# A change to a kernel

A Trainium2 kernel in raw Bass. Each change is traced through the code before it is run; then its result is given, and at the end why.

## The inputs

From the reference program:

~~~python
D_MODEL = 1024
BATCH = 1
SEQ = 512
DEPTH = 2
DEC_BATCH = 8
DEC_SEQ = 4
PAST_LEN = 2048
PAGE_SIZE = 128
N_HEADS = 8
N_KV_HEADS = 2
HEAD_DIM = D_MODEL // N_HEADS
KV_GROUP = N_HEADS // N_KV_HEADS
ROT_DIM = HEAD_DIM // 4
IDX_HEADS = 8
IDX_DIM = 64
IDX_ROT = IDX_DIM // 4
TOPK_MAX = 256
CONV_CH = D_MODEL
CONV_W = 3
D_FF = 4 * D_MODEL
N_META = 16
ROPE_THETA = 500000.0
QBLK = 128
LN_EPS = 1e-5
ALPHA = (2 * DEPTH) ** 0.25
BETA = (8 * DEPTH) ** -0.25
Q_W = N_HEADS * HEAD_DIM
KV_W = N_KV_HEADS * HEAD_DIM
IQ_W = IDX_HEADS * IDX_DIM
SPLITS = (Q_W, KV_W, KV_W, IQ_W, IDX_DIM, IDX_HEADS, CONV_CH, CONV_CH, CONV_CH, D_MODEL, D_MODEL)
P_TOTAL = Q_W + 2 * KV_W + IQ_W + IDX_DIM + IDX_HEADS + 3 * CONV_CH + 2 * D_MODEL
kernel_name = 'dsa_shortconv_gated_hybrid_step'
_drawn_inputs = setup_inputs
def setup_inputs(seed: int = 0) -> dict:
    key = jax.random.key(seed)
    ks = jax.random.split(key, 24)
    n_pages = PAST_LEN // PAGE_SIZE
    n_pool = (DEC_BATCH * n_pages * 5) // 4
    f32 = jnp.float32
    nrm = lambda k, s: jax.random.normal(k, s, f32)
    perm = jax.random.permutation(ks[0], n_pool)[:DEC_BATCH * n_pages]
    return {
        'x_prompt': nrm(ks[1], (BATCH, SEQ, D_MODEL)),
        'x_sample': nrm(ks[2], (DEC_BATCH, DEC_SEQ, D_MODEL)),
        'cache_k': nrm(ks[3], (DEPTH, n_pool, PAGE_SIZE, N_KV_HEADS, HEAD_DIM)),
        'cache_v': nrm(ks[4], (DEPTH, n_pool, PAGE_SIZE, N_KV_HEADS, HEAD_DIM)),
        'cache_idx_k': nrm(ks[5], (DEPTH, n_pool, PAGE_SIZE, IDX_DIM)),
        'state_conv': nrm(ks[6], (DEPTH, DEC_BATCH, CONV_W - 1, CONV_CH)),
        'page_table': perm.reshape(DEC_BATCH, n_pages).astype(jnp.int32),
        'meta_tokens': nrm(ks[7], (N_META, D_MODEL)),
        'w_in': nrm(ks[8], (DEPTH, D_MODEL, P_TOTAL)) * D_MODEL ** -0.5,
        'conv_w': nrm(ks[9], (DEPTH, CONV_W, CONV_CH)) * CONV_W ** -0.5,
        'w_attn_out': nrm(ks[10], (DEPTH, Q_W, D_MODEL)) * Q_W ** -0.5,
        'w_conv_out': nrm(ks[11], (DEPTH, CONV_CH, D_MODEL)) * CONV_CH ** -0.5,
        'w_o': nrm(ks[12], (DEPTH, D_MODEL, D_MODEL)) * (D_MODEL ** -0.5 * BETA),
        'ln1_g': 1.0 + 0.02 * nrm(ks[13], (DEPTH, D_MODEL)),
        'ln1_b': 0.02 * nrm(ks[14], (DEPTH, D_MODEL)),
        'w_up': nrm(ks[15], (DEPTH, D_MODEL, D_FF)) * D_MODEL ** -0.5,
        'w_down': nrm(ks[16], (DEPTH, D_FF, D_MODEL)) * (D_FF ** -0.5 * BETA),
        'ln2_g': 1.0 + 0.02 * nrm(ks[17], (DEPTH, D_MODEL)),
        'ln2_b': 0.02 * nrm(ks[18], (DEPTH, D_MODEL)),
    }
def setup_inputs(seed=0):
    import zlib
    import numpy as np
    out = dict(_drawn_inputs(seed))
    spreads = {}
    factors = {}
    for name, (base, spread) in spreads.items():
        noise = np.random.default_rng([zlib.crc32(name.encode()), seed]).standard_normal(out[name].shape)
        drawn = base * np.exp(spread * noise) if base else spread * noise
        out[name] = __import__('jax').numpy.asarray(drawn.astype(out[name].dtype))
    for name, factor in factors.items():
        out[name] = (out[name] * factor).astype(out[name].dtype)
    return out
~~~

## The kernel

This version passes the check below. Parts that the changes do not touch are left out, as marked.

~~~python
from contextlib import ExitStack, contextmanager
import concourse.bass as bass
from concourse import mybir
F32 = mybir.dt.float32
F32R = mybir.dt.float32r
BF16 = mybir.dt.bfloat16
I32 = mybir.dt.int32
U32 = mybir.dt.uint32
ACT = mybir.ActivationFunctionType
ALU = mybir.AluOpType
AX_X = mybir.AxisListType.X
P = 128
# ... lines 13 to 15 left out
SEQ, N_META = 512, 16
# ... lines 17 to 31 left out
TOPK_P, TOPK_S = SEQ // 4, 256
CW = 3
DFF = 4096
NG = DFF // DM
P_TOTAL = 7240
COL_Q, COL_K, COL_V, COL_QI, COL_KI = 0, 1024, 1280, 1536, 2048
COL_H, COL_BG, COL_CG, COL_GA, COL_GB = 2120, 3144, 4168, 5192, 6216
UE_W = 2 + RP + NB * (2 + NS)
ALPHA = float((2 * DEPTH) ** 0.25)
EPS = 1e-5
SC_HD = float(HD) ** -0.5
SC_WI = float(IH) ** -0.5 * float(ID) ** -0.5
NEG_KEY = -3.0e38
NEG_TAKEN = -3.3e38
NEG_CUT = -3.2e38
NEG_MASK = -1.0e30
TILES = [(0, 128), (128, 128), (256, 128), (384, 128), (512, 16), (528, 32)]
PTILES = TILES[:5]
KW = [min(c + 128, RP) for c, _ in PTILES]
USES = (73, 72)
SLOT_USES = (62, 62, 6, 5, 5, 5)
PAIR_USES = 60
READY, HIDDEN = 56, 38
QH, GA, GATES, CONV, GB, AO, WO, MLP = -1, 0, 1, 4, 5, 6, 7, 8
P1_SLOT, P1_SLOT_USE = (2, 3, 4, 5, 0, 1, 2, 4, 5), (0, 0, 0, 0, 0, 0, 1, 1, 1)
ORDER = (4, 0, 1, 2, 3)
def phase_use(s, ph):
    return (9, 8)[s] + 4 * ph
def slot_use(ph):
    return 5 + 4 * ph
def gate_use(k, hh, i):
    n = 3 * hh + k
    return n % 2, i * 3 + (phase_use(n % 2, GATES) + n // 2)
def gate_slot_use(k, hh, i):
    return i * 3 + (slot_use(GATES) + (3 * hh + k) // 2)
JOBS = ([(0, 0), (0, 1), (0, 4), (0, 2), (0, 3)] + [(c, r) for c in (1, 2, 3) for r in range(4)]
        + [(4, 0), (4, 4), (4, 1), (4, 2), (4, 3)] + [(c, r) for c in (5, 6, 7) for r in range(4)])
ROWS = (P, P, P, P, GRP * 16)
# ... lines 70 to 76 stand in the diff
def gates_done(a, n):
# ... lines 78 to 84 stand in the diff
    return (KW[r] + P - 1) // P
def apart(eng, started):
    eng.sem_inc(started, 1)
class Chain:
    def __init__(self, eng, sem, started):
        self.eng, self.sem, self.started, self.base, self.k = eng, sem, started, 0, 0
    def link(self, ins, alone=False):
        ins.then_inc(self.sem, 1)
        self.k += 1
        self.eng.wait_ge(self.sem, self.base + self.k)
        if alone:
            apart(self.eng, self.started)
    def wait(self, behind=0):
        self.eng.wait_ge(self.sem, self.base + self.k - behind)
        apart(self.eng, self.started)
    def count(self, ins):
        ins.then_inc(self.sem, 1)
        self.k += 1
    @contextmanager
    def fori(self, n, per):
        apart(self.eng, self.started)
        with self.eng.Fori(0, n) as i:
            base, k = self.base, self.k
            self.base, self.k = base + k + i * per, 0
            yield i
            assert self.k == per, (self.k, per)
        self.base, self.k = base, k + n * per
def trunk_program(nc, a):
    with ExitStack() as ctx:
        def sb(name, shape, dt):
            return ctx.enter_context(nc.sbuf_tensor(name, shape, dt))
        def arena(name, nbytes):
            off = (nc.sbuf_base + 31) // 32 * 32
            sb(name, [P, nbytes // 4], F32)
            return off
        def at(name, shape, dt, off):
            return nc.alloc_sbuf_tensor_at(name, shape, dt, offset=off)
# ... lines 122 to 126 left out
        KVB = [[at(f"KVB{s}{b4}", [P, 4, KV_W], F32, o + 4096 * b4) for b4 in range(4)]
               for s, o in enumerate((off_ahh, off_ahl + 1536))]
# ... lines 129 to 131 left out
        IKB = [at(f"IKB{g}", [P, 4, TPP, ID], F32, o) for g, o in enumerate((off_ahh, off_ahl))]
# ... lines 133 to 148 left out
        RELU_P = [at(f"RELU_P{i}", [P, RP], F32, o + 2048 + 2112 * i) for i in range(2)]
        ROPE = at("ROPE", [P, R], F32, o + 2048 + 4224)
        KIT = [at(f"KIT{i}", [P, 512], F32, o + 2048 * (i + 1)) for i in range(4)]
        assert off_bb + 8192 <= o + 2048 + 4224
        KDh = at("KDh", [P, RP], F32R, o + 2048 + 4224 + 4 * R)
        off_u = arena("r_u", 14528)
        RELU_S = [at(f"RELU_S{g}", [P, KEYS_S], F32, o) for g, o in enumerate((off_u, off_ahh))]
        UE = at("UE", [P, UE_W], F32, off_u)
        CY = at("CY", [P, R], F32, off_u + 2336)
        ICOS, ISIN = at("ICOS", [P, R], F32, off_u), at("ISIN", [P, R], F32, off_u + 2240)
        QCOS, QSIN = at("QCOS", [32, R], F32, off_u + 4480), at("QSIN", [32, R], F32, off_u + 6720)
        KI, KD = at("KI", [P, R], F32, off_u + 8960), at("KD", [P, R], F32, off_u + 11200)
        KDl = at("KDl", [P, R], F32R, off_u + 11200)
        QS = at("QS", [P, NB, IH, NS], F32, off_u + 13440)
        PP = [at(f"PP{i}", [P, RP], F32, off_u + 4576 + 2112 * i) for i in range(2)]
        PPT = [at(f"PPT{i}", [P, 512], F32, off_u + 8800 + 2048 * i) for i in range(2)]
        QT = at("QT", [P, KVH, GRP * 16], F32, off_u + 12896)
        BLK = at("BLK", [P, P], F32, off_u + 13408)
        bs = at("bs", [P, 16], F32, off_u + 13920)
        MS = at("MS", [RS, KEYS_S], BF16, off_u)
        QP = at("QP", [P, NB, KVH, HEADS, NS], F32, off_u + 4160)
        KTR = [at(f"KTR{i}", [P, 512], F32, off_u + 6208 + 2048 * i) for i in range(4)]
        MT = [at(f"MT{i}", [P, R], F32, off_u + 2240 * i) for i in range(4)]
        NAT = [at(f"NAT{i}", [P, DM], F32, off_u + 4096 * i) for i in range(3)]
        ST = [sb(f"ST{s}", [P, KC, P], F32) for s in range(2)]
        WH = [sb(f"WH{s}", [P, KC, P], F32R) for s in range(2)]
        WL = [sb(f"WL{s}", [P, KC, P], F32R) for s in range(2)]
        for s, o in ((2, off_bb), (3, off_bb + 8192), (4, off_sg + 8960), (5, off_q + 8960)):
            WH.append(at(f"WH{s}", [P, KC, P], F32R, o))
            WL.append(at(f"WL{s}", [P, KC, P], F32R, o + 4096))
        KT = sb("KT", [P, KVH, R], F32)
        VN = sb("VN", [P, 6, KV_W], F32)
        off_m = arena("r_m", 2 * sum(KW[1:]) + 4 * KEYS_S)
        MP, o = [None], off_m
        for r in range(1, 5):
# ... lines 184 to 190 stand in the diff
        VT = at("VT", [P, KVH, R], F32, off_m)
        PALL = at("PALL", [P, P], F32, off_m + 1024)
        SCN = at("SCN", [P, P], F32, off_m + 2 * 4 * R)
        QIh = [at(f"QIh{c}", [P, RP], F32R, off_m + 8 * R + 4 * P + 4 * RP * c if c < 3 else off_u) for c in range(4)]
        SELF = at("SELF", [RS, 2, P], F32, off_m)
        SQ = at("SQ", [P, KC, RH], F32, off_m)
        off_w = arena("r_w", 6 * (ID + IH) * 4)
        WKN = at("WKN", [P, 6, ID + IH], F32, off_w)
        CSN = at("CSN", [P, 2, P], F32, off_w)
        ident = sb("ident", [P, P], F32)
        identb = sb("identb", [P, P], BF16)
        repb = sb("repb", [16, GRP * 16], BF16)
        caus = sb("caus", [P, P], F32)
        causb = sb("causb", [P, P], BF16)
        ones = sb("ones", [P, P], F32)
        selb = sb("selb", [RS, 2, P], BF16)
        expand = sb("expand", [P, P], F32)
        pick = sb("pick", [P, 2, RS], F32)
        newok = sb("newok", [RS, RS], F32)
        PTT = sb("PTT", [P, 112], F32)
        PL = sb("PL", [P, 56], F32)
        SCT = sb("SCT", [P, P], F32)
        CSO = sb("CSO", [P, 18, KC], F32)
        WIB = sb("WIB", [P, 2, RS], F32)
        PTB = sb("PTB", [P, NB], I32)
        SEG = sb("SEG", [P, 1], F32)
        IDX = sb("IDX", [P, NB], U32)
        IDXH = sb("IDXH", [P, 4, NB], U32)
        top = sb("top", [P, 4, 8], F32)
        st = sb("st", [P, 16], F32)
        stp = sb("stp", [P, 2, 4], F32)
        eps, one = sb("eps", [P, 1], F32), sb("one", [P, 1], F32)
        PS = [ctx.enter_context(nc.psum_tensor(f"PS{s}", [P, 2, 512], F32)) for s in range(2)]
        PB = ctx.enter_context(nc.psum_tensor("PB", [P, 4, 512], F32))
        HALF = [PS[i // 2][:, i % 2, 0:RH] for i in range(4)]
# ... lines 226 to 249 left out
        dve_own = sem("dve_own")
# ... lines 251 to 272 left out
        ct_in, ct_mm, ct_rd, blk_in = sem("ct_in"), sem("ct_mm"), sem("ct_rd"), sem("blk_in")
# ... lines 274 to 297 left out
        def _(sp):
# ... lines 299 to 313 left out
            for l in range(DEPTH):
                for j, n in enumerate(("ln1_g", "ln1_b", "ln2_g", "ln2_b")):
# ... lines 316 to 319 left out
            for l in range(DEPTH):
# ... lines 321 to 335 left out
                with sp.Fori(0, 4) as i:
                    for hh in range(2):
                        for k, col in enumerate((COL_H, COL_CG, COL_BG)):
# ... lines 339 to 365 left out
        def _(pool):
            def rest(s, n, slot):
                pool.wait_ge(hi_done[s], n + 1)
                pool.tensor_tensor(WL[slot][:, :, :], ST[s][:, :, :], WH[slot][:, :, :].bitcast(F32),
                                   ALU.subtract).then_inc(lo_done[s], 1)
# ... lines 371 to 376 left out
            for l in range(DEPTH):
# ... lines 378 to 457 left out
                def column_rests(ph, slots):
                    for t, slot in enumerate(slots):
# ... lines 460 to 467 left out
        def _(pe):
# ... lines 469 to 516 left out
            for t, (c0, n) in enumerate(XT):
# ... lines 518 to 526 left out
            for l in range(DEPTH):
# ... lines 528 to 552 left out
                def column_chunks(ph):
                    at_k = [0]
                    def go(n):
                        for _ in range(n):
# ... lines 557 to 570 left out
                for t, (c0, n) in enumerate(TILES):
# ... lines 572 to 578 left out
                for p in range(16):
# ... lines 580 to 589 left out
                    for k0 in range(0, KW[r], 512):
                        k1 = min(k0 + 512, KW[r])
                        for i, (x, y) in enumerate(((QIh[c], KDh), (QIl[:, c], KDh), (QIh[c], KDl))):
# ... lines 593 to 607 left out
                for t, (c0, n) in enumerate(TILES):
# ... lines 609 to 663 left out
                jobs = l * len(JOBS)
                gate_k = [0]
                def gate_products(n):
                    for _ in range(n):
                        u, k = gate_k[0] // KC, gate_k[0] % KC
                        s = u % 2
                        if k == 0:
                            pe.wait_ge(lo_done[s], use(s, phase_use(s, GATES) + u // 2 + 2))
                            pe.wait_ge(evac_done[s], l * PAIR_USES + slot_use(GATES) + u // 2 + 1)
                        mm = pair_products(PS[s], s, AXh, AXl, k)
                        if k == KC - 1:
                            mm.then_inc(mm_done[s], 1)
                        gate_k[0] += 1
                def p_logits(j):
                    c, r = JOBS[j]
                    n, m = c // GRP, ROWS[r]
                    behind = 0 if r == 4 or j > 0 and JOBS[j - 1][1] == 4 else 1
# ... lines 681 to 688 left out
                        if r == 4:
                            pe.matmul(bank, repb[0:16, :], MP[4][0:16, k0:k1], start=True, stop=False)
                        else:
                            pe.matmul(bank, identb[:, :], (causb if r == 0 else MP[r])[:, k0:k1], start=True, stop=False)
                        mm = pe.matmul(bank, q, KT[:, n, k0:k1], start=False, stop=True)
                    mm.then_inc(lp_mm, 1)
                def p_transposes(j):
                    r = JOBS[j][1]
                    m = ROWS[r]
                    pe.wait_ge(pp_norm, jobs + j + 1)
                    if j > 0:
                        pe.wait_ge(pp_e, jobs + j)
                        apart(pe, started)
                    for kt in range(keys(r)):
                        k1 = min(P, KW[r] - P * kt)
                        tr = pe.transpose(PB[0:k1, 2, m * kt:m * kt + m], PP[j % 2][0:m, P * kt:P * kt + k1],
                                          ident[0:m, 0:m])
                    tr.then_inc(pp_t, 1)
                def p_values(j):
                    c, r = JOBS[j]
                    n, m = c // GRP, ROWS[r]
                    pe.wait_ge(pp_e, jobs + j + 1)
                    apart(pe, started)
                    if j > 0:
                        pe.wait_ge(op_e, jobs + j)
                    if step[0] > 0:
                        pe.wait_ge(ct_rd, l * STEPS + step[0])
                    for kt in range(keys(r)):
                        k1 = min(P, KW[r] - P * kt)
                        mm = pe.matmul(PB[:, 3, 0:m], VN[0:k1, kt, HD * n:HD * n + HD],
                                       PPT[j % 2][0:k1, m * kt:m * kt + m], start=(kt == 0), stop=(kt == keys(r) - 1))
                    mm.then_inc(op_mm, 1)
                step = [0]
                def counts(j):
# ... lines 723 to 729 stand in the diff
                pe.wait_ge(mp_ready, l + 1)
                pe.wait_ge(q_ready, l + 1)
                pe.wait_ge(qst_done, l + 1)
                pe.wait_ge(blk_in, l * 32 + 32)
                p_logits(0)
                gate_products(PRE[1])
                p_logits(1)
                p_transposes(0)
                gate_products(PRE[2])
                for j in range(len(JOBS)):
                    if j + 2 < len(JOBS):
                        p_logits(j + 2)
# ... lines 742 to 756 stand in the diff
                with pe.Fori(0, 4) as i:
                    for s in range(2):
                        unit(s, l * USES[s] + i + phase_use(s, CONV), l * PAIR_USES + i + slot_use(CONV), AHh, AHl,
                             ready=l * READY + 17 if s == 0 else None)
                gb_k = [0]
                def gb_products(n):
                    for _ in range(n):
                        u, k = gb_k[0] // KC, gb_k[0] % KC
                        s = u % 2
                        if k == 0:
                            pe.wait_ge(lo_done[s], l * USES[s] + phase_use(s, GB) + u // 2 + 2)
                            if u == 0:
                                pe.wait_ge(evac_done[0], l * PAIR_USES + slot_use(GB) + 1)
                            else:
                                pe.wait_ge(evac_done[1 - s], l * PAIR_USES + slot_use(GB) + (u - 1) // 2 + 2)
                        mm = pair_products(PS[0], s, AXh, AXl, k)
                        if k == KC - 1:
                            mm.then_inc(mm_done[s], 1)
                        gb_k[0] += 1
                pe.wait_ge(cso_ready, l + 1)
                pe.transpose(PB[:, 0, 0:P], CSO[:, 0:16, :].rearrange("p r c -> p (r c)"), ident[:, :])
                pe.transpose(PB[0:16, 0, P:2 * P], CSO[:, 16:18, :].rearrange("p r c -> p (r c)"),
                             ident[:, :]).then_inc(cso_t, 1)
                gb_products(KC)
                pe.wait_ge(qp_ready, l + 1)
                pe.wait_ge(cso_e, l + 1)
                pe.wait_ge(evac_done[1], l * PAIR_USES + slot_use(GB) + 1)
                new_l = PS[1][:, 0, 0:RS]
                out_s = PB[:, 3, 0:KV_W]
                def o_transposes(g):
                    pe.wait_ge(os_e, l * 2 + g + 1)
                    for n in range(KVH):
                        tr = pe.transpose(PB[:, 3, KV_W + P * n:KV_W + P * n + P], O_S[:, HD * n:HD * n + HD], ident[:, :])
                    tr.then_inc(ot_t, 1)
# ... lines 791 to 884 left out
                for h in range(2):
                    for k in range(KC):
                        if h == 0:
                            pe.wait_ge(o_split, l * KC + k + 1)
                        elif k == 0:
# ... lines 890 to 970 left out
        def _(act):
# ... lines 972 to 1011 left out
            for t, (src, n) in enumerate(srcs):
                act.dma_start(XIN[t][0:n, :], src).then_inc(x_in[t], 16)
            for t, (c0, n) in enumerate(XT):
# ... lines 1015 to 1032 left out
            for l in range(DEPTH):
# ... lines 1034 to 1112 left out
                for t, (c0, n) in enumerate(TILES):
# ... lines 1114 to 1156 left out
                act.copy(TKX[:, 0:512], PB[:, 0, :]).then_inc(tks_past, 1)
                act.dma_start(ZK[:, :], a["c_kidx"]).then_inc(blk_in, 16)
                act.dma_start(BLK[:, :], a["c_blk"]).then_inc(blk_in, 16)
# ... lines 1160 to 1174 left out
                def gate_ends(a, n):
                    for u in gates_done(a, n):
# ... lines 1177 to 1195 left out
                jobs = l * len(JOBS)
                def p_exp(j):
                    r = JOBS[j][1]
# ... lines 1199 to 1202 left out
                    act.activation(PP[j % 2][0:m, 0:KW[r]],
                                   PB[0:m].rearrange("p b k -> p (b k)")[:, job_col(j):job_col(j) + KW[r]],
                                   ACT.Exp, bias=stp[0:m, j % 2, 0:1], scale=SC_HD,
                                   accum_out=stp[0:m, j % 2, 1:2]).then_inc(lp_exp, 1)
                def p_norm(j):
                    r = JOBS[j][1]
# ... lines 1209 to 1211 left out
                def p_turned(j):
                    r = JOBS[j][1]
# ... lines 1214 to 1222 left out
                def p_out(j):
                    c, r = JOBS[j]
# ... lines 1225 to 1237 left out
                for j in range(len(JOBS)):
                    if j + 1 < len(JOBS):
                        p_turned(j + 1)
                    p_out(j)
                    if j + 2 < len(JOBS):
                        p_exp(j + 2)
                        p_norm(j + 2)
                    gate_ends(slot_at(j), SLOT_FILL[j])
# ... lines 1246 to 1277 left out
                for g in range(2):
# ... lines 1279 to 1315 left out
                    for c in (4, 0, 1, 2, 3):
                        src, w = (PB[:, c, :], 512) if c < 4 else (PS[1][:, 0, 0:RS], RS)
                        act.activation(PS_S[:, 512 * c:512 * c + w], src, ACT.Exp, bias=st[:, 5:6], scale=SC_HD,
                                       accum_out=st[:, 6 + c:7 + c]).then_inc(ls_exp, 1)
# ... lines 1320 to 1441 left out
        def _(dve):
# ... lines 1443 to 1448 left out
            for t, (c0, n) in enumerate(XT):
                dve.wait_ge(setup_e, t + 1)
                apart(dve, started)
                dve.tensor_tensor(AXl[:, :, c0:c0 + n], X[:, :, c0:c0 + n], AXh[:, :, c0:c0 + n].bitcast(F32),
                                  ALU.subtract).then_inc(setup_l, 1)
# ... lines 1454 to 1457 left out
            def half_rows():
                for h in range(4):
                    e = dve.tensor_scalar(IDXH[:, h, :], IDX[:, :], 4.0, float(h), ALU.mult, ALU.add)
                return e
            own.link(dve.tensor_scalar(IDX[:, :], PTB[:, :], float(PAGE // TPP), SEG[:, 0:1], ALU.mult, ALU.add))
# ... lines 1463 to 1465 left out
            def split(hi, lo, src):
                own.link(dve.tensor_copy(hi, src))
                dve.tensor_tensor(lo, src, hi.bitcast(F32), ALU.subtract).then_inc(a_ready, 1)
# ... lines 1469 to 1472 left out
            def ln_center(q):
                h = q % 2
                dve.wait_ge(ln_sum, q + 1)
                for p in range(2):
                    x = X[:, 4 * p:4 * p + 4, RH * h:RH * h + RH]
                    dve.tensor_tensor(x, x, PB[:, 2 * h, 0:RH].unsqueeze(1).to_broadcast([P, 4, RH]), ALU.subtract
                                      ).then_inc(ln_dev, 1)
            def ln_squares_sum(q):
                h = q % 2
                dve.wait_ge(ln_sq, 2 * q + 2)
                for n in (4, 2):
                    own.link(dve.tensor_tensor(SQ[:, 0:n, :], SQ[:, 0:n, :], SQ[:, n:2 * n, :], ALU.add))
                dve.tensor_tensor(SS[:, RH * h:RH * h + RH], SQ[:, 0, :], SQ[:, 1, :], ALU.add).then_inc(ln_red, 1)
# ... lines 1486 to 1489 left out
            def ln_scale(q, c0, c1, lows=True):
                h, j = q % 2, q // 2 % 2
                rows = slice(RH * h, RH * h + RH)
                for c in range(c0, c1 + 2 * (c1 == KC)):
                    if c < KC:
                        dve.scalar_tensor_tensor(X[:, c, rows], X[:, c, rows], PL[:, 16 * j + c:16 * j + c + 1], RSTD[:, rows],
                                                 ALU.mult, ALU.mult).then_inc(ln_norm, 1)
                    if c > 1 and lows:
                        dve.wait_ge(ln_aff, q * KC + c - 1)
                        dve.tensor_tensor(AXl[:, c - 2, rows], X[:, c - 2, rows], AXh[:, c - 2, rows].bitcast(F32),
                                          ALU.subtract).then_inc(a_ready, 1)
            for l in range(DEPTH):
                def use(s, n):
                    return l * USES[s] + n
                def rope(v, cos, sin, mask, tmp):
                    apart(dve, started)
                    own.link(dve.stream_shuffle(tmp, v, mask))
                    dve.tensor_tensor(v, v, cos, ALU.mult)
                    own.link(dve.tensor_tensor(tmp, tmp, sin, ALU.mult))
                    own.link(dve.tensor_tensor(v, v, tmp, ALU.add))
                if l > 0:
# ... lines 1511 to 1515 left out
                    own.link(dve.tensor_scalar(IDX[:, :], IDX[:, :], float(n_rows), None, ALU.add))
# ... lines 1517 to 1530 left out
                def in_parts(hi, lo, v):
                    own.link(dve.tensor_copy(hi, v))
                    return dve.tensor_tensor(lo, v, hi.bitcast(F32), ALU.subtract)
# ... lines 1534 to 1551 left out
                dve.tensor_scalar(WKN[:, 1:4, ID:ID + IH], WKN[:, 1:4, ID:ID + IH], SC_WI, None, ALU.mult)
                own.link(dve.tensor_scalar(WKN[0:16, 4, ID:ID + IH], WKN[0:16, 4, ID:ID + IH], SC_WI, None, ALU.mult))
                dve.wait_ge(wi_mm, l + 1)
                dve.tensor_copy(SCT[:, :], PB[:, 1, P:2 * P])
                for g in range(2):
                    e = dve.scalar_tensor_tensor(WIB[:, g, :], PB[:, 1, 0:RS], SC_WI, pick[:, g, :], ALU.mult, ALU.mult)
# ... lines 1558 to 1560 left out
                for r in range(1, 5):
                    c0, n = PTILES[r]
                    for h in range(IH):
# ... lines 1564 to 1567 left out
                        if h == 0:
                            e = dve.tensor_scalar(TK[r][0:n, :], RELU_P[j % 2][0:n, 0:KW[r]], w, None, ALU.mult)
                        else:
                            e = dve.scalar_tensor_tensor(TK[r][0:n, :], RELU_P[j % 2][0:n, 0:KW[r]], w, TK[r][0:n, :],
                                                         ALU.mult, ALU.add)
                        e.then_inc(sc_acc, 1)
                        if j % 4 == 1 and j > 1:
                            q_rope(j // 4)
                        j += 1
                apart_drain(dve).then_inc(q_ready, 1)
                dve.wait_ge(sc_acc, l * 32 + 32)
                for r in range(1, 5):
                    n = PTILES[r][1]
                    e = dve.scalar_tensor_tensor(TK[r][0:n, P * r:P * r + n], caus[0:n, 0:n], NEG_KEY,
                                                 TK[r][0:n, P * r:P * r + n], ALU.mult, ALU.add)
                own.link(e)
                with own.fori(TOPK_P // 8, 8):
                    for r in range(1, 5):
                        n = PTILES[r][1]
                        own.wait(behind=3)
                        own.count(dve.max(top[0:n, r - 1, :], TK[r][0:n, :]))
                    for r in range(1, 5):
                        n = PTILES[r][1]
                        own.wait(behind=3)
                        own.count(dve.match_replace(TK[r][0:n, :], top[0:n, r - 1, :], TK[r][0:n, :], NEG_TAKEN))
                own.wait()
                dve.wait_ge(kv_e, l * 6 + 6)
                for r in range(1, 5):
                    n = PTILES[r][1]
                    e = dve.tensor_scalar(MP[r][0:n, :], TK[r][0:n, :], NEG_CUT, NEG_MASK, ALU.is_gt, ALU.mult)
                e.then_inc(mp_ready, 1)
                dve.wait_ge(w_mm, l + 1)
                dve.wait_ge(tks_past, l + 1)
                dve.wait_ge(blk_in, l * 32 + 32)
                own.link(dve.memset(TKX[:, 512:544], NEG_KEY))
                dve.scalar_tensor_tensor(TKX[0:RS, 512:544], newok[:, :], NEG_KEY, PB[0:RS, 1, 0:RS],
                                         ALU.mult, ALU.add).then_inc(tks_ready, 1)
                dve.wait_ge(tks_ready, l + 1)
# ... lines 1606 to 1662 stand in the diff
                    m = ROWS[r]
                    dve.wait_ge(lp_mm, jobs + j + 1)
                    if j >= 2:
                        dve.wait_ge(lp_exp, jobs + j - 1)
                        apart(dve, started)
                    own.link(dve.tensor_reduce(stp[0:m, j % 2, 2:3],
                                               PB[0:m].rearrange("p b k -> p (b k)")[:, job_col(j):job_col(j) + KW[r]],
                                               AX_X, ALU.max))
                    dve.tensor_scalar(stp[0:m, j % 2, 0:1], stp[0:m, j % 2, 2:3], -SC_HD, None, ALU.mult).then_inc(lp_max, 1)
                def p_inv(j):
                    m = ROWS[JOBS[j][1]]
                    dve.wait_ge(lp_exp, jobs + j + 1)
                    dve.reciprocal(stp[0:m, j % 2, 3:4], stp[0:m, j % 2, 1:2]).then_inc(lp_inv, 1)
                cys = CY[:, RP:R].rearrange("p (b t) -> p b t", t=NS)
                def taps(c):
                    return [PL[:, c + (32 + KC * t):c + (33 + KC * t)] for t in range(CW)]
                def gate_c(u):
                    c, s, t = u // 3, u % 2, (u - 1) % 2
                    dve.wait_ge(evac_done[t], l * PAIR_USES + slot_use(GATES) + (u - 1) // 2 + 2)
                    dve.wait_ge(mm_done[s], l * SLOT_USES[s] + slot_use(GATES) + u // 2 + 2)
                    for a_, z in ((UE[:, 2:2 + RH], PS[s][:, 0, 0:RH]),
                                  (UE[:, 2 + RH:2 + RP], PS[s][:, 1, 0:RP - RH]),
                                  (past_t[:, :, 2:6], PS[s][:, 1, RP - RH:RH].rearrange("p (b t) -> p b t", t=NS))):
                        g = dve.tensor_tensor(a_, z, a_, ALU.mult)
                    g.then_inc(evac_done[s], 1)
                    dve.wait_ge(evac_done[s], l * PAIR_USES + slot_use(GATES) + u // 2 + 2)
                    dve.tensor_copy(CSO[:, 16:18, c], UE[:, RP:RP + 2])
                    dve.tensor_copy(CSO[:, 0:16, c].rearrange("p (b t) -> p b t", t=2), past_t[:, :, 4:6])
                    own.link(dve.tensor_copy(past_t[:, :, 0:2], state[:, :, :, c]))
                    dve.tensor_scalar(CY[:, 0:RP], UE[:, 0:RP], taps(c)[0], None, ALU.mult)
                    own.link(dve.tensor_scalar(cys, past_t[:, :, 0:NS], taps(c)[0], None, ALU.mult))
                def gate_c_rest(u):
                    c = u // 3
                    w = taps(c)
                    dve.scalar_tensor_tensor(CY[:, 0:RP], UE[:, 1:1 + RP], w[1], CY[:, 0:RP], ALU.mult, ALU.add)
                    own.link(dve.scalar_tensor_tensor(cys, past_t[:, :, 1:1 + NS], w[1], cys, ALU.mult, ALU.add))
                    dve.scalar_tensor_tensor(CY[:, 0:RP], UE[:, 2:2 + RP], w[2], CY[:, 0:RP], ALU.mult, ALU.add)
                    dve.scalar_tensor_tensor(cys, past_t[:, :, 2:2 + NS], w[2], cys, ALU.mult, ALU.add).then_inc(conv_done, 1)
                def gate_b(u):
                    c, s = u // 3, u % 2
                    dve.wait_ge(conv_done, l * KC + c + 1)
                    dve.wait_ge(mm_done[s], l * SLOT_USES[s] + slot_use(GATES) + u // 2 + 2)
                    dve.tensor_tensor(halves(CY[:, :]), PS[s][:, :, 0:RH], halves(CY[:, :]), ALU.mult
                                      ).then_inc(evac_done[s], 1)
                    dve.wait_ge(evac_done[s], l * PAIR_USES + slot_use(GATES) + u // 2 + 2)
                    dve.sem_inc(cy_done, 1)
                def gate_b_rest(u):
                    c = u // 3
                    dve.wait_ge(cy_high, l * KC + c + 1)
                    apart(dve, started)
                    dve.tensor_tensor(AHl[:, c, :], CY[:, :], AHh[:, c, :].bitcast(F32), ALU.subtract).then_inc(a_ready, 1)
                threshold(0)
                step = 1
                late = None
                p_max(0)
                p_inv(0)
                p_max(1)
                p_inv(1)
                def gates(a, n):
                    last = None
                    for u in gates_done(a, n):
                        if u % 3 == 1:
                            gate_c(u)
                            last = u
                        if u % 3 == 2:
                            if last is not None:
                                gate_c_rest(last)
                            gate_b(u)
                            last = u
                    return last
                late = gates(PRE[0] - KC, PRE[1] + PRE[2] + KC)
                for j in range(len(JOBS)):
                    if j + 2 < len(JOBS):
                        p_max(j + 2)
                    if late is not None:
# ... lines 1738 to 1744 stand in the diff
                gate_b_rest(late)
                assert step == STEPS + 1
                apart_drain(dve).then_inc(cso_ready, 1)
                own.link(dve.tensor_scalar(JK[:, :], TKX[:, :], bs[:, 8:9], NEG_MASK, ALU.is_le, ALU.mult))
                past_m = MS[:, 0:PAST].rearrange("r (h j a p) -> r h a j p", h=2, j=4, a=2)
                for b in range(4):
                    rows = slice(32 * b, 32 * b + 32)
                    dve.scalar_tensor_tensor(past_m[:, b % 2, b // 2], ZK[rows, 0:512].rearrange("r (j p) -> r j p", j=4),
                                             bs[rows, 9:10], JK[rows, 0:512].rearrange("r (j p) -> r j p", j=4),
                                             ALU.is_gt, ALU.mult)
                own.link(dve.scalar_tensor_tensor(MS[:, PAST:KEYS_S], ZK[0:RS, 512:544], bs[0:RS, 9:10], JK[0:RS, 512:544],
                                                  ALU.is_gt, ALU.mult))
                dve.wait_ge(op_e, jobs + len(JOBS))
                own.link(dve.memset(QP[:, :, :, :, :], 0.0))
                for n in range(KVH):
                    e = dve.tensor_copy(QP[:, :, n, GRP * n:GRP * n + GRP, :],
                                        Q[:, GRP * n:GRP * n + GRP, RP:R].rearrange("p h (b s) -> p b h s", s=NS))
                e.then_inc(qp_ready, 1)
                apart_drain(dve).then_inc(masks_ready, 1)
                def sigmoid(v):
                    own.link(dve.reciprocal(v, v))
                dve.wait_ge(inv_done, l * 16 + KC)
                for c in range(KC):
                    sigmoid(SG[:, c, :])
                def gb(u):
                    dve.wait_ge(inv_done, l * 16 + KC + u + 1)
                    sigmoid(GE[:, :])
                    dve.tensor_tensor(BB[:, u, :], BB[:, u, :], GE[:, :], ALU.mult).then_inc(gb_mul, 1)
                gb(0)
                for g in range(2):
                    for c in range(4):
                        dve.wait_ge(ls_mm, l * 10 + 5 * g + c + 1)
                        dve.reduce_max(st[:, c:c + 1], PB[:, c, :], AX_X)
                        if g == 1 and c == 2:
# ... lines 1779 to 1782 left out
                    dve.tensor_scalar(st[:, 5:6], st[:, 13:14], -SC_HD, None, ALU.mult).then_inc(ls_max, 1)
# ... lines 1784 to 1787 left out
                    else:
# ... lines 1789 to 1792 left out
                        for c in range(KC):
                            own.link(dve.tensor_copy(AXh[:, c, 0:RP], Q[:, c, 0:RP]))
                            dve.tensor_tensor(AXl[:, c, 0:RP], Q[:, c, 0:RP], AXh[:, c, 0:RP].bitcast(F32), ALU.subtract
# ... lines 1796 to 1800 left out
                    dve.tensor_scalar(O_S[:, :], PB[:, 3, 0:KV_W], st[:, 12:13], None, ALU.mult
# ... lines 1802 to 1806 left out
                dve.tensor_tensor(AXl[:, :, RP:R], Q[:, :, RP:R], AXh[:, :, RP:R].bitcast(F32), ALU.subtract
                                  ).then_inc(a_ready, KC)
                gb(7)
                with own.fori(4, 2 * 2) as i:
                    for s in range(2):
                        dve.wait_ge(mm_done[s], l * SLOT_USES[s] + i + (slot_use(AO) + 2))
                        dve.tensor_tensor(halves(MT[s][:, :]), PS[s][:, :, 0:RH], halves(chunk(SG, i * 2 + s)), ALU.mult
                                          ).then_inc(evac_done[s], 1)
                        dve.wait_ge(evac_done[s], l * PAIR_USES + i + (slot_use(AO) + 2))
                        own.link(dve.tensor_tensor(MT[s][:, :], MT[s][:, :], chunk(BB, i * 2 + s), ALU.add))
                        split(chunk(AHh, i * 2 + s), chunk(AHl, i * 2 + s), MT[s][:, :])
                def xs_add(t, rows, last=None):
                    if t == 0:
                        own.link(dve.tensor_copy(XS[:, rows], X[:, t, rows]))
                    elif t < KC - 1:
                        own.link(dve.tensor_tensor(XS[:, rows], XS[:, rows], X[:, t, rows], ALU.add))
                    else:
                        dve.tensor_tensor(XS[:, rows], XS[:, rows], X[:, t, rows], ALU.add).then_inc(xs_ready, 1)
                both = slice(0, R)
                def residual(x, z, scale):
                    if scale is None:
                        return dve.tensor_tensor(x, x, z, ALU.add)
                    return dve.scalar_tensor_tensor(x, x, scale, z, ALU.mult, ALU.add)
# ... lines 1830 to 1860 left out
                def hidden(n, h, hh, hl):
                    dve.wait_ge(relu_h, l * 38 + n + 1)
                    own.link(dve.tensor_tensor(h, h, h, ALU.mult))
                    dve.tensor_tensor(hl, h, hh.bitcast(F32), ALU.subtract).then_inc(hid_ready, 1)
# ... lines 1865 to 1945 left out
def kernel(**inputs):
# ... lines 1947 to 1961 left out
    return tuple(r.results[0][f"{name}_dram"] for name, _ in _OUTS)
~~~

## The check

Each version is built for the chip and then run in the instruction-level simulator with its race detector on. The run must end, and the outputs must be finite and agree with the reference within bounds. A version can fail by a data race, a semaphore race, a deadlock, NaN or inf, wrong values, a read of memory that it has not written, or a refusal by the build. The simulator fills memory that was never written with NaN and refuses most reads of bytes that still belong to an earlier tile. The race detector takes semaphore waits and drains, with what follows from them, as order. Queue order serves between TensorE's matmuls and transposes, except in the row-tile case below; on another engine it does not order a compute instruction's write after an earlier compute instruction's read, whatever the distance. It also counts as data races, when nothing orders them, two engines on one PSUM bank and 32-partition quadrant, reads included; two matmuls from different row tiles of one tiling mode into one bank and quadrant; and two Pool instructions in which different Q7 cores both read or both write the same 16 partitions, the cores being counted from each operand's start partition. A wait on an engine's compute instruction covers its earlier compute instructions. Most reads of SBUF or PSUM bytes last written under another tensor's name are refused, padding included.

## Change 1, to the kernel above

~~~diff
--- before.py
+++ after.py
@@ -70,7 +70,7 @@
 PRE = (18, 3, 3)
 SLOT_FILL = [4 if j % 17 == 1 else 5 for j in range(len(JOBS))]
 GA_FILL = (4, 4) + (2,) * 22 + (6, 6)
-STEPS = 45
+STEPS = 24
 WIDE = 4 * 544
 def job_col(j):
     return 512 * (j % 2)
@@ -78,7 +78,7 @@
     return range(a // KC, (a + n) // KC)
 def slot_at(j):
     return sum(PRE) + sum(SLOT_FILL[:j])
-TWO_COUNTS = [j for j in range(len(JOBS)) if all(u % 3 == 0 for u in gates_done(slot_at(j), SLOT_FILL[j]))][-11:]
+COUNTS = [j for j in range(len(JOBS)) if all(u % 3 != 1 for u in gates_done(slot_at(j), SLOT_FILL[j]))][:STEPS]
 def ga_done(i):
     return range(sum(GA_FILL[:i]) // KC, sum(GA_FILL[:i + 1]) // KC)
 def keys(r):
@@ -184,7 +184,7 @@
             MP.append(at(f"MP{r}", [P, KW[r]], BF16, o))
             o += 2 * KW[r]
         TKX, ZK = at("TKX", [P, 544], F32, o), at("ZK", [P, 544], F32, o + 2176)
-        JK = at("JK", [P, 544], BF16, o + 4352)
+        JK, JK1, JK2 = (at(f"JK{k}", [P, 544], BF16, o + 4352 + 1088 * k) for k in range(3))
         PS_S = at("PS_S", [P, KEYS_S], F32, off_m)
         KTX = KTR + [at(f"KTX{i}", [P, 512], F32, off_m + 2048 * i) for i in range(4)]
         O_S = at("O_S", [P, KV_W], F32, off_m + 8320)
@@ -723,7 +723,7 @@
                     pe.wait_ge(op_e, jobs + j + 1)
                     apart(pe, started)
                     pe.wait_ge(ct_in, l * STEPS + step[0] + 1)
-                    pe.matmul(PB[:, 3, 508:509], BLK[:, :], bs[:, 0:1], start=True, stop=True).then_inc(ct_mm, 1)
+                    pe.matmul(PB[:, 3, 508:511], BLK[:, :], bs[:, 10:13], start=True, stop=True).then_inc(ct_mm, 1)
                     step[0] += 1
                 gate_products(PRE[0])
                 pe.wait_ge(tks_ready, l + 1)
@@ -742,15 +742,10 @@
                     if j + 1 < len(JOBS):
                         p_transposes(j + 1)
                     p_values(j)
-                    if j in TWO_COUNTS:
-                        gate_products(2)
+                    gate_products(3)
+                    if j in COUNTS:
                         counts(j)
-                        gate_products(SLOT_FILL[j] - 2)
-                        counts(j)
-                    else:
-                        gate_products(3)
-                        counts(j)
-                        gate_products(SLOT_FILL[j] - 3)
+                    gate_products(SLOT_FILL[j] - 3)
                 assert gate_k[0] == 24 * KC and step[0] == STEPS
                 pe.wait_ge(op_e, jobs + len(JOBS))
                 apart(pe, started)
@@ -1606,57 +1601,80 @@
                 dve.memset(UE[:, 0:2], 0.0).then_inc(ue_init, 1)
                 past_t = UE[:, 2 + RP:UE_W].rearrange("p (b t) -> p b t", t=6)
                 state = SCT[:, :].rearrange("p (b t c) -> p b t c", b=NB, c=KC)
-                total = PB[:, 3, 508:509]
-                def count(x, bound, op):
+                totals = PB[:, 3, 508:511]
+                cand, digit = bs[:, 2:3].bitcast(I32), bs[:, 3:4].bitcast(I32)
+                def tried(k):
+                    return bs[:, 13 + k:14 + k]
+                def count(x, k, bound, op):
+                    return dve.tensor_scalar((JK, JK1, JK2)[k][:, :], x, bound, 0.0, op, ALU.add, accum_out=bs[:, 10 + k:11 + k])
+                def digits(i, w, limit):
+                    dve.tensor_scalar(JK[:, 0:w], totals[:, 0:w], limit, 0.0, ALU.is_le, ALU.add, accum_out=bs[:, 1:2]
+                                      ).then_inc(ct_rd, 1)
+                    dve.wait_ge(ct_rd, l * STEPS + i)
                     apart(dve, started)
-                    dve.tensor_scalar(JK[:, :], x, bound, 0.0, op, ALU.add, accum_out=bs[:, 0:1]).then_inc(ct_in, 1)
+                def counts_below(x):
+                    for k in range(3):
+                        e = count(x, k, tried(k), ALU.is_lt)
+                    e.then_inc(ct_in, 1)
                 def threshold(i):
                     if i > 0:
                         dve.wait_ge(ct_mm, l * STEPS + i)
                         apart(dve, started)
                     if i == 0:
-                        count(TKX[:, :], 0.0, ALU.is_lt)
+                        own.link(dve.memset(bs[:, 10:13], 0.0))
+                        count(TKX[:, :], 0, 0.0, ALU.is_lt).then_inc(ct_in, 1)
                     elif i == 1:
-                        dve.tensor_scalar(bs[:, 6:7], total, float(WIDE - TOPK_S), 2.0, ALU.is_le, ALU.mult).then_inc(ct_rd, 1)
+                        dve.tensor_scalar(bs[:, 6:7], totals[:, 0:1], float(WIDE - TOPK_S), 2.0, ALU.is_le, ALU.mult
+                                          ).then_inc(ct_rd, 1)
                         dve.wait_ge(ct_rd, l * STEPS + i)
                         apart(dve, started)
                         dve.tensor_scalar(bs[:, 4:5], bs[:, 6:7], -1.0, None, ALU.add)
                         dve.tensor_scalar(bs[:, 5:6], bs[:, 6:7], (WIDE - 2.0 * TOPK_S + 1) / 2, TOPK_S - 1.0, ALU.mult, ALU.add)
-                        own.link(dve.memset(bs[:, 2:3], 2.0))
+                        dve.memset(bs[:, 2:3], 0.0)
+                        for k, v in enumerate((2.0 ** -63, 2.0, 2.0 ** 65)):
+                            e = dve.memset(tried(k), v)
+                        own.link(e)
                         own.link(dve.tensor_scalar(TKX[:, :], TKX[:, :], bs[:, 4:5], None, ALU.mult))
-                        count(TKX[:, :], bs[:, 2:3], ALU.is_lt)
-                    elif i <= 32:
-                        dve.tensor_scalar(bs[:, 3:4].bitcast(I32), total, bs[:, 5:6], 2.0 ** (32 - i), ALU.is_gt, ALU.mult
-                                          ).then_inc(ct_rd, 1)
+                        counts_below(TKX[:, :])
+                    elif i <= 16:
+                        s = 33 - 2 * i
+                        digits(i, 3, bs[:, 5:6])
+                        own.link(dve.tensor_scalar(digit, bs[:, 1:2], 2.0 ** s, None, ALU.mult))
+                        if i < 16:
+                            for k in range(3):
+                                dve.scalar_tensor_tensor(tried(k).bitcast(I32), cand, (k + 1) << (s - 2), digit,
+                                                         ALU.bitwise_or, ALU.bitwise_or)
+                            own.link(dve.tensor_tensor(cand, cand, digit, ALU.bitwise_or))
+                            counts_below(TKX[:, :])
+                        else:
+                            dve.scalar_tensor_tensor(tried(0).bitcast(I32), cand, 1, digit, ALU.bitwise_or, ALU.bitwise_or)
+                            own.link(dve.tensor_tensor(cand, cand, digit, ALU.bitwise_or))
+                            count(TKX[:, :], 0, tried(0), ALU.is_lt).then_inc(ct_in, 1)
+                    elif i == 17:
+                        digits(i, 1, bs[:, 5:6])
+                        own.link(dve.tensor_scalar(digit, bs[:, 1:2], 1.0, None, ALU.mult))
+                        own.link(dve.tensor_tensor(cand, cand, digit, ALU.bitwise_or))
+                        dve.tensor_tensor(bs[:, 8:9], bs[:, 2:3], bs[:, 4:5], ALU.mult)
+                        own.link(dve.tensor_scalar(TKX[:, :], TKX[:, :], bs[:, 4:5], None, ALU.mult))
+                        count(TKX[:, :], 0, bs[:, 8:9], ALU.is_gt).then_inc(ct_in, 1)
+                    elif i == 18:
+                        dve.tensor_scalar(bs[:, 7:8], totals[:, 0:1], -1.0, TOPK_S - 1.0, ALU.mult, ALU.add).then_inc(ct_rd, 1)
                         dve.wait_ge(ct_rd, l * STEPS + i)
                         apart(dve, started)
-                        cand, rej = bs[:, 2:3].bitcast(I32), bs[:, 3:4].bitcast(I32)
-                        if i < 32:
-                            own.link(dve.scalar_tensor_tensor(cand, cand, 1 << (31 - i), rej, ALU.bitwise_or, ALU.bitwise_xor))
-                            count(TKX[:, :], bs[:, 2:3], ALU.is_lt)
-                        else:
-                            own.link(dve.tensor_tensor(cand, cand, rej, ALU.bitwise_xor))
-                            dve.tensor_tensor(bs[:, 8:9], bs[:, 2:3], bs[:, 4:5], ALU.mult)
-                            own.link(dve.tensor_scalar(TKX[:, :], TKX[:, :], bs[:, 4:5], None, ALU.mult))
-                            count(TKX[:, :], bs[:, 8:9], ALU.is_gt)
-                    elif i == 33:
-                        dve.tensor_scalar(bs[:, 7:8], total, -1.0, TOPK_S - 1.0, ALU.mult, ALU.add).then_inc(ct_rd, 1)
-                        dve.memset(bs[:, 9:10], 0.5)
+                        dve.memset(bs[:, 9:10], 0.0)
+                        for k in range(3):
+                            dve.memset(tried(k), 0.25 * (k + 1))
                         own.link(dve.scalar_tensor_tensor(ZK[:, :], TKX[:, :], bs[:, 8:9], ZK[:, :], ALU.not_equal, ALU.add))
-                        count(ZK[:, :], bs[:, 9:10], ALU.is_lt)
+                        counts_below(ZK[:, :])
                     else:
-                        if i == 34:
-                            dve.wait_ge(ct_rd, l * STEPS + 33)
-                            apart(dve, started)
-                        dve.tensor_scalar(bs[:, 3:4], total, bs[:, 7:8], 2.0 ** (33 - i), ALU.is_gt, ALU.mult).then_inc(ct_rd, 1)
-                        dve.wait_ge(ct_rd, l * STEPS + i)
-                        apart(dve, started)
+                        w = 2.0 ** (36 - 2 * i)
+                        digits(i, 3, bs[:, 7:8])
+                        own.link(dve.scalar_tensor_tensor(bs[:, 9:10], bs[:, 1:2], w, bs[:, 9:10], ALU.mult, ALU.add))
                         if i < STEPS:
-                            own.link(dve.scalar_tensor_tensor(bs[:, 9:10], bs[:, 9:10], 2.0 ** (32 - i), bs[:, 3:4],
-                                                              ALU.add, ALU.subtract))
-                            count(ZK[:, :], bs[:, 9:10], ALU.is_lt)
-                        else:
-                            own.link(dve.tensor_tensor(bs[:, 9:10], bs[:, 9:10], bs[:, 3:4], ALU.subtract))
+                            for k in range(3):
+                                e = dve.tensor_scalar(tried(k), bs[:, 9:10], (k + 1) * w / 4, None, ALU.add)
+                            own.link(e)
+                            counts_below(ZK[:, :])
                 jobs = l * len(JOBS)
                 def p_max(j):
                     r = JOBS[j][1]
@@ -1738,7 +1756,7 @@
                         (gate_c_rest if late % 3 == 1 else gate_b_rest)(late)
                     if j + 2 < len(JOBS):
                         p_inv(j + 2)
-                    for _ in range(2 if j in TWO_COUNTS else 1):
+                    if j in COUNTS:
                         threshold(step)
                         step += 1
                     late = gates(slot_at(j), SLOT_FILL[j])
~~~

### Trace

1. Hunks in order.
 - `STEPS` goes 45→24; every `l * STEPS` base of `ct_in`, `ct_mm`, `ct_rd` moves with it.
 - `TWO_COUNTS` becomes `COUNTS`, the first 24 jobs in which no unit with `u % 3 == 1` ends.
 - `JK1`, `JK2` (bf16, 1088 bytes each) are added in arena `r_m`.
 - The PE count matmul becomes three columns: `PB[:, 3, 508:511]` from `bs[:, 10:13]`.
 - The PE job loop makes at most one count per job.
 - `threshold` is rewritten as a base-4 search using `bs` columns 1 to 15.
 - The DVE loop calls `threshold` only for `j in COUNTS`.

2. Are there 24 counts? `JOBS` has 5+12+5+12 = 34 entries. `sum(PRE)` = 24 and the fills sum to 34·5−2 = 168, so 192 = 24·8 products. Slots begin at 24, 29, 33, 38, and so on. Unit 4 ends at product 40, in j=3; units 7, 10, 13, 16, 19, 22 end in j = 8, 12, 17, 22, 27, 32. That leaves 27 jobs, and the first 24 stop at j=29. PE's `step[0]` reaches 24. DVE starts at `step = 1` and finishes at 25 = `STEPS + 1`. Both assertions hold.

3. Semaphore totals per layer. `ct_in` rises once for each of i=0..23: i=0, i=1, fourteen at 2..15, then 16, 17, 18, and 19..23, giving 24. `ct_mm` rises 24 times. `ct_rd` rises once for each of i=1..24, giving 24. At i=1 the DVE waits for `ct_mm >= 24l+1`, and at i=24 for `24l+24`. PE's `p_values` waits `ct_rd >= l * STEPS + step[0]`, so the read of `totals` precedes the next write of bank 3. The bases agree.

4. Can the sparser schedule deadlock? At j=0 PE issues `p_values(0)`, three gate products, then `counts(0)`, which needs `ct_in` 1 from `threshold(0)` and `op_e` from `p_out(0)`. The DVE waits for `ct_mm` 1 only after `p_max(2)` and `p_inv(2)`, and PE issues `p_logits(2)` before the count. At j=3 neither side counts; PE's wait for `ct_rd` 3 at `p_values(3)` is met by `threshold(3)`, executed in DVE's j=2. At j=29 `threshold(24)` supplies the last `ct_rd`, needed from j=30 on. A unit begun in `gate_products(3)` needs its buffer's previous unit evacuated; that unit ended at least eight products earlier, while a slot holds at most five. No cycle follows.

5. Space. `KW` is 128, 256, 384, 512, 528, so `o` ends at `off_m + 2·1680` = +3360. `JK` starts at +7712, `JK1` at +8800, and `JK2` ends at +10976. The arena has 3360 + 4·2080 = 11680 bytes, so it fits. The new bytes overlap `QIh[1]` and `QIh[2]` (7104 to 11328), read by the score products. The DVE has passed `sc_acc` 32, which follows every prompt score, before `threshold(0)`. `O_S` (8320 to 9344) is written later, after `ct_in` and `ct_mm` have covered the last count writes. `JK1` and `JK2` are never read.

6. First reads and operand legality. At i=0 `bs[:, 10:13]` is set to zero and linked before one column is counted, so the three-column matmul reads written bytes. `tried(k)` is written at i=1 under a link. Column 15 is the last of `bs`'s 16. `digits` takes one PSUM tensor and one `[P, 1]` scalar, with an fp32 accumulator. Bank 3's other users stay in columns 0..127 during the jobs; `out_s` comes after them. The matmul's `start=True` clears bits in the bank, but the `p_values` group ahead of it has already closed.

7. Values. At i=1 the bounds 2^-63, 2, 2^65 are 0x20000000, 0x40000000, 0x60000000, the three digits of bits 30:29. At i=2, s=29; the next bounds add `(k + 1) << 27`. At i=15, s=3; at i=16, s=1, then bit 0 alone is tried and settled at i=17. The digit is the number of totals at or below the limit, matching the old rule of rejecting a bit when the total exceeds it. 3·2^29 fits int32 exactly. For ties, w runs from 2^-2 at i=19 to 2^-12 at i=24, the old finest step. The arithmetic is right.

8. Order inside the DVE for i=2..15. `digits` ends by waiting `ct_rd`, and the product into `digit` is linked. Then:
 `dve.scalar_tensor_tensor(tried(k).bitcast(I32), cand, (k + 1) << (s - 2), digit, ...)` three times, with neither increment nor wait,
 followed at once by `own.link(dve.tensor_tensor(cand, cand, digit, ALU.bitwise_or))`.
 Does anything order the write of `cand` (`bs[:, 2:3]`) after the three reads of it? The link's wait comes behind the writing instruction, so it cannot help. The last wait ahead of the readers is the link on `digit`, issued before they start. No wait or drain stands between reader and writer. The check states that outside TensorE queue order does not order a write after an earlier read, whatever the distance. The Trainium skill's VectorE page likewise calls the per-instruction DRAIN a start-to-start gap and not a visibility fence, and says it does not make a same-engine read-after-write safe.

9. Could the old code have had the same pair? Its `cand` update was one instruction reading and writing `cand` in place, linked before the count; the readers before it were covered by `ct_in`→`ct_mm`. The top-k loop also waits with `own.wait(behind=3)` between `max` reading `TK[r]` and `match_replace` writing it. So the reader/writer pair is new: splitting bounds from prefix created it.

10. Remaining pairs. At i=16 the single `scalar_tensor_tensor` reads `cand` and the next instruction writes it: the same fault. At i=17 the product into `bs[:, 8:9]` comes after a link, and the next link covers it before the count. At i=18 `bs[:, 7:8]` is covered by the link on `ZK`. For i≥19 `bs[:, 9:10]` is linked before the bounds read it, and its next write follows `ct_mm`. Rewriting `tried(k)` follows `ct_in`→`ct_mm`, which covers the counts that read it. `digits` overwrites `bs[:, 1:2]` after its reader was linked.

11. Weighing. Counts, space, values and cross-engine waits close. The unordered write of `cand` behind its three readers stands on every schedule, first met at `threshold(2)` of layer 0. The forecast is a data race on `bs[:, 2:3]` between VectorE instructions. The remaining doubt is whether the detector separates two adjacent instructions of one engine for this kind of pair, and the check's wording says it does.

Verdict before the run: it fails with a data race (chance of passing: 7 in 100).

### Result

The version passed the check.

## Why change 1 passed

A near version failed with a data race:

~~~text
RaceCondition: Single-core race (core 0)
WRITE(JK_139) without proper synchronization with prior op WRITE(JK_139) which is DVE instruction #302, but this WRITE is only synchronized with DVE instructions through #301.
Prior Instruction I-19670 : DVE TensorScalarPtr wait:S[dve_own]>=193 out=[dt.bfloat16@JK_139_set:[[544, 128], [1, 544]], dt.float32@bs_111_set+10:[[16, 128], [1, 1]]] in=[dt.float32@TKX_137_set:[[544, 128], [1, 544]], dt.float32@bs_111_set+13:[[16, 128], [1, 1]], 0] op0=AluOpType.is_lt reverse0=False op1=AluOpType.add reverse1=False apply_transpose=False is_tensor_scalar_addr=False is_scalar_tensor_tensor=False is_tensor_tensor_scan=False negate_second_output=False 
[cut]
~~~

From that version to this one:

~~~diff
--- before.py
+++ after.py
@@ -185,5 +185,5 @@
             o += 2 * KW[r]
         TKX, ZK = at("TKX", [P, 544], F32, o), at("ZK", [P, 544], F32, o + 2176)
-        JK = at("JK", [P, 544], BF16, o + 4352)
+        JK, JK1, JK2 = (at(f"JK{k}", [P, 544], BF16, o + 4352 + 1088 * k) for k in range(3))
         PS_S = at("PS_S", [P, KEYS_S], F32, off_m)
         KTX = KTR + [at(f"KTX{i}", [P, 512], F32, off_m + 2048 * i) for i in range(4)]
@@ -1607,7 +1607,7 @@
                     return bs[:, 13 + k:14 + k]
                 def count(x, k, bound, op):
-                    return dve.tensor_scalar(JK[:, :], x, bound, 0.0, op, ALU.add, accum_out=bs[:, 10 + k:11 + k])
+                    return dve.tensor_scalar((JK, JK1, JK2)[k][:, :], x, bound, 0.0, op, ALU.add, accum_out=bs[:, 10 + k:11 + k])
                 def digits(i, w, limit):
-                    dve.tensor_scalar(bs[:, 0:w], totals[:, 0:w], limit, 0.0, ALU.is_le, ALU.add, accum_out=bs[:, 1:2]
+                    dve.tensor_scalar(JK[:, 0:w], totals[:, 0:w], limit, 0.0, ALU.is_le, ALU.add, accum_out=bs[:, 1:2]
                                       ).then_inc(ct_rd, 1)
                     dve.wait_ge(ct_rd, l * STEPS + i)
~~~

The easiest place to break is the three counts that `counts_below` issues back to back, with no wait between them. Each also writes an elementwise result that is never read. In this version `(JK, JK1, JK2)[k][:, :]` gives each count its own scratch, and `bs[:, 10 + k:11 + k]` its own sum. The three write disjoint bytes, and `e.then_inc(ct_in, 1)` on the last covers the earlier two.

The near version wrote `JK[:, :]` in all three. Its message shows a first count (`bs_111_set+10`, bound `bs_111_set+13`) as DVE #302, while the next `JK` write is synchronized only through #301. The deciding rule comes from that message: two Vector writes of the same bytes need a wait or an explicit drain between them, even when adjacent.

The other changed line moves the output of `digits` from `bs[:, 0:w]` to `JK[:, 0:w]`. With `w` = 3 the old form covered column 1, the accumulator, and column 2, `cand`; its effect was not run. The new write to `JK` is ordered after the counts through `ct_in` and `ct_mm`.

The `cand` update behind its three readers was not reported. Likely this is because the writing `tensor_tensor` reads `cand` itself, but no message names the pair. The pass settles nothing about the chip.

The trace in hindsight. Step 8 went wrong. It made a certain failure of `own.link(dve.tensor_tensor(cand, cand, digit, ALU.bitwise_or))` following three readers of `cand`. It assumed that the check's sentence on a write after an earlier read applies unchanged when the writer also reads those bytes. The instruction is in place, and the run reported nothing there or in its twin at i=16. The printed code shows the in-place form, but not how the detector treats it, so step 11's "on every schedule" was too strong.

Step 8 also leaned on the VectorE page's stale read-after-write, which is a different hazard from a write after a read. Step 9's `own.wait(behind=3)` lines also order writes before reads, so they do not isolate this rule.

Step 5 summed the bytes of `JK1` and `JK2` correctly and called them never read, but did not say why they exist: they separate three unwaited writes. The counts in steps 2 and 3 stand.

To carry over. When one Vector instruction becomes several issued without waits, check that each writes its own bytes, unused elementwise outputs included. Treat a write after a read as a separate question, and do not call it certain where the writer updates its operand in place.
